# A change to a kernel

A Trainium2 kernel in Tile for eight cores. Each change is traced through the code before it is run; then its result is given, and at the end why.

## The inputs

From the reference program:

~~~python
D_MODEL = 1024
BATCH = 1
SEQ = 512
DEPTH = 1
N_HEADS_A = 8
HEAD_DIM = 64
WIDTH_A = N_HEADS_A * HEAD_DIM
KV_RANK = 128
IDX_HEADS = 8
IDX_DIM = 64
TOPK_MAX = 256
N_HEADS_B = 8
WIDTH_B = N_HEADS_B * HEAD_DIM
BLOCK_Q = 128
N_BUCKETS = 32
MAX_EXACT = N_BUCKETS // 2
MAX_DISTANCE = 128
ATTN_SCALE = HEAD_DIM ** -0.5
IDX_SCALE = (IDX_HEADS ** -0.5) * (IDX_DIM ** -0.5)
N_GROUPS = 4
EXPERTS_PER_GROUP = 8
N_EXPERTS = N_GROUPS * EXPERTS_PER_GROUP
D_EXPERT = 256
TOP_K_INNER = 2
PLE_DIM = 256
EPS = 1e-6
_COLS = [
    ("q_a", WIDTH_A),
    ("c_kv", KV_RANK),
    ("q_idx", IDX_HEADS * IDX_DIM),
    ("k_idx", IDX_DIM),
    ("w_idx", IDX_HEADS),
    ("qkv_b", 3 * WIDTH_B),
    ("gate_a", D_MODEL),
    ("gate_b", D_MODEL),
]
IN_COLS = sum(c for _, c in _COLS)
kernel_name = "hybrid_dsa_stickbreak_hmoe_block"
_drawn_inputs = setup_float32
def setup_float32(seed: int = 0) -> dict:
    key = jax.random.key(0)
    ks = jax.random.split(key, 24)
    f32 = jnp.float32
    def nrm(k, shape, fan_in):
        return jax.random.normal(k, shape, f32) * (fan_in ** -0.5)
    def gain(k, shape):
        return 1.0 + 0.05 * jax.random.normal(k, shape, f32)
    return {
        "x": jax.random.normal(ks[0], (BATCH, SEQ, D_MODEL), f32),
        "p": jax.random.normal(ks[1], (DEPTH, BATCH, SEQ, PLE_DIM), f32),
        "attn_norm": gain(ks[2], (DEPTH, D_MODEL)),
        "w_in": nrm(ks[3], (DEPTH, D_MODEL, IN_COLS), D_MODEL),
        "kv_norm": gain(ks[4], (DEPTH, KV_RANK)),
        "w_uk": nrm(ks[5], (DEPTH, N_HEADS_A, KV_RANK, HEAD_DIM), KV_RANK),
        "w_uv": nrm(ks[6], (DEPTH, N_HEADS_A, KV_RANK, HEAD_DIM), KV_RANK),
        "rel_bias": 0.5 * jax.random.normal(ks[7], (N_BUCKETS, N_HEADS_A), f32),
        "w_branch_a": nrm(ks[8], (DEPTH, WIDTH_A, D_MODEL), WIDTH_A),
        "w_branch_b": nrm(ks[9], (DEPTH, WIDTH_B, D_MODEL), WIDTH_B),
        "w_out": nrm(ks[10], (DEPTH, D_MODEL, D_MODEL), D_MODEL),
        "ffn_norm": gain(ks[11], (DEPTH, D_MODEL)),
        "w_r1": nrm(ks[12], (DEPTH, D_MODEL, N_GROUPS), D_MODEL),
        "b_r1": 0.01 * jax.random.normal(ks[13], (DEPTH, N_GROUPS), f32),
        "w_r2": nrm(ks[14], (DEPTH, N_GROUPS, D_MODEL, EXPERTS_PER_GROUP), D_MODEL),
        "b_r2": 0.01 * jax.random.normal(ks[15], (DEPTH, N_GROUPS, EXPERTS_PER_GROUP), f32),
        "w_gate": nrm(ks[16], (DEPTH, N_EXPERTS, D_MODEL, D_EXPERT), D_MODEL),
        "w_up": nrm(ks[17], (DEPTH, N_EXPERTS, D_MODEL, D_EXPERT), D_MODEL),
        "w_down": nrm(ks[18], (DEPTH, N_EXPERTS, D_EXPERT, D_MODEL), D_EXPERT),
        "ple_norm": gain(ks[19], (DEPTH, D_MODEL)),
        "w_ple_gate": nrm(ks[20], (DEPTH, D_MODEL, D_MODEL), D_MODEL),
        "w_ple": nrm(ks[21], (DEPTH, PLE_DIM, D_MODEL), PLE_DIM),
        "final_norm": gain(ks[22], (D_MODEL,)),
    }
def setup_float32(seed=0):
    import zlib
    import numpy as np
    out = dict(_drawn_inputs(seed))
    spreads = {}
    factors = {'kv_norm': 3.131, 'b_r1': 8.0, 'b_r2': 6.96, 'ple_norm': 18.36}
    for name, (base, spread) in spreads.items():
        noise = np.random.default_rng([zlib.crc32(name.encode()), seed]).standard_normal(out[name].shape)
        drawn = base * np.exp(spread * noise) if base else spread * noise
        out[name] = jnp.asarray(drawn.astype(out[name].dtype))
    for name, factor in factors.items():
        out[name] = (out[name] * factor).astype(out[name].dtype)
    return out
def setup_inputs():
    return {k: jnp.asarray(v).astype(jnp.bfloat16) for k, v in setup_float32(0).items()}
~~~

## The kernel

This version passes the check below. Parts that the changes do not touch are left out, as marked.

~~~python
import math
import ml_dtypes
import numpy as np
import concourse.bass as bass
from concourse import mybir
from concourse.bass import AP
from concourse.libnrt import PhysicalAddress, get_dma_mask_from_physical, logical_to_physical_core_id
F32, BF, F16 = mybir.dt.float32, mybir.dt.bfloat16, mybir.dt.float16
ALU, ACTF, AX = mybir.AluOpType, mybir.ActivationFunctionType, mybir.AxisListType
CHIP = [list(range(8))]
EPS = 1e-6
BIG = 1e30
FAR = 2.0**100
class Exchanges:
    def __init__(self, tc, bufs, stream):
        self.tc, self.names = tc, list(bufs)
        self.ctx = tc.collective(replica_groups=CHIP, shared_outs=list(bufs.values()), sems=len(bufs), stream=stream)
        self.cc = self.ctx.__enter__()
    def _send(self, name, dst, src, **pattern):
        sem = self.cc.sems[self.names.index(name)]
        inc = self.cc.remote_dma_broadcast_einops(dst, src, remote_sem=sem, **pattern)
        self.cc.wait_inc(sem, inc, acquire=[dst])
    def gather(self, name, dst, src, pattern="R p f -> S p R f"):
        self._send(name, dst, src, repeat=pattern)
    def scatter(self, name, dst, src):
        self._send(name, dst, src, rearrange="R P S F -> S P R F")
    def to_first(self, waits, pieces):
        for arm in self.tc.SwitchCoreId([mybir.EngineType.Pool]):
            rank, node = arm.logical % 8, arm.node_id_4
            chip = [logical_to_physical_core_id(arm.logical - rank + r, node, trn_type="TRN2") for r in range(8)]
            masks = [get_dma_mask_from_physical(core, chip[0]) for core in chip]
            pa = PhysicalAddress.from_phys(chip[0], node_id=node)
            def wait(name, n, dst):
                if rank == 0:
                    self.cc.wait_inc(self.cc.sems[self.names.index(name)], n * sum(bin(m).count("1") for m in masks), acquire=[dst])
            for w in waits[:-1]:
                wait(*w)
            for name, slots, src in pieces:
                self.cc.remote_dma(
                    slots(rank), src, remote_sem=self.cc.sems[self.names.index(name)], pid=pa.pnc, routing_id=pa.rid,
                    dma_engine_mask=masks[rank],
                )
            for w in waits[-1:]:
                wait(*w)
    def close(self):
        self.ctx.__exit__(None, None, None)
def input_shard_spec():
    return {}
def _bucket(d):
    if d < 16:
        return max(d, 0)
    return min(31, 16 + int(math.log(d / 16) / math.log(8.0) * 16 + 1e-9))
SHARE = {}
for _group in (
    "wbb wpg", "sgx x1q", "wac wd", "wg wple", "hta ym", "rel3 xT", "kta selT0", "rw x1", "widx yr",
    "hl x3", "hg az0 oex x1p", "junk az1 sg3", "sp0 ple", "r2n selTx", "rel1 x1g thx", "tb hidx", "pown hidTx", "qt ybm", "qlo yam", "kb h2", "qb y", "s1 junk4", "hh x3g", "wuk h3", "cta th0",
    "ct th1", "cmask pT3", "sp1 hid0", "rel2 hid1", "vt pT2", "wqkv oe0", "x2 sgo xp", "wba sel", "wout xg", "ukt selT1",
):
    for _name in _group.split():
        SHARE[_name] = _group.split()[0]
class Packer:
    def __init__(self):
        self.cols, self.at, self.n = [], {}, 0
    def add(self, name, a):
        full = np.zeros((128, a.shape[1]), np.float32)
        full[: a.shape[0]] = a
        self.at[name] = (self.n, a.shape[1])
        self.cols.append(full)
        self.n += a.shape[1]
    def array(self, dtype):
        return np.concatenate(self.cols, 1).astype(dtype)
def _tables():
    p = np.arange(128)
    ce, cb, cf = Packer(), Packer(), Packer()
    ce.add("ident", np.eye(128))
    cb.add("negtri", -(p[:, None] >= p[None, :]).astype(np.float32))
    cb.add("negone", -np.ones((128, 128)))
    for i in (1, 2, 3):
        for seg in (0, 1):
            if i == 1 and seg == 1:
                continue
            m = np.zeros((128, 128))
            for j in range(16):
                m[64 * seg + 16 * (i - 1) + j, 8 * j + np.arange(8)] = 1
            cb.add("rsel%d%d" % (i, seg), m)
    cb.add("iota", np.tile(np.arange(128) + 1, (128, 1)))
    q = p % 64
    cb.add("tri64", (q[:, None] < q[None, :]).astype(np.float32))
    cb.add("one64", np.ones((128, 128)))
    cf.add("neghalf", -0.5 * np.ones((128, 8)))
    cf.add("ident32", np.eye(128))
    cf.add("jmask", (p[:, None] % 16 == np.arange(16)[None, :]).astype(np.float32))
    cf.add("bi", (q[:, None] // 16 == np.arange(4)[None, :]).astype(np.float32))
    cf.add("ones", np.ones((128, 128)))
    cf.add("pair", (q[:, None] == q[None, :]).astype(np.float32))
    cf.add("quad", (p[:, None] % 32 == p[None, :] % 32).astype(np.float32))
    key = np.arange(256)
    cm = np.full((8, 112, 256), -BIG, np.float32)
    neg0 = np.zeros((8, 128, 128), np.float32)
    for c in range(8):
        for i in (1, 2, 3):
            for seg in (0, 1):
                if i == 1 and seg == 1:
                    continue
                for j in range(16):
                    k = key + 256 * seg
                    cm[c, 64 * seg + 16 * (i - 1) + j] = np.where(k <= 128 * i + 16 * c + j, -1e-30 * k, -BIG)
        neg0[c] = np.where(np.arange(128)[None, :] <= 16 * c + p[:, None] // 8, 0.0, -BIG)
    oh = np.zeros((32, 384), np.float32)
    for v in range(384):
        d = 256 - v
        if d >= 0:
            oh[_bucket(d), v] += 1
            oh[31, v] -= 1
    return ce, cb, cf, cm, neg0, oh
def kernel(tc, ins, outs):
    nc = tc.nc
    out = outs[0]
    pool = tc.sbuf_pool(name="sb", bufs=1)
    psum = tc.psum_pool(name="ps", bufs=1)
    with pool as sb, psum as pp, tc.manual_schedule():
        _body(tc, nc, ins, out, sb, pp)
def _body(tc, nc, ins, out, sb, pp):
    V, S, G, T, SP = nc.vector, nc.scalar, nc.gpsimd, nc.tensor, nc.sync
    def st(name, shape, dt=BF):
        return sb.tile(shape, dt, name=name, tag=SHARE.get(name, name))
    def pt(bank, name, shape, dt=F32):
        return pp.tile(shape, dt, name=name, tag="bank%d" % bank)
    def mm(o, l, r, start=True, stop=True):
        T.matmul(o, lhsT=l, rhs=r, start=start, stop=stop)
    BFN = ml_dtypes.bfloat16
    ce_, cb_, cf_, cm_, neg0_, oh_ = _tables()
    cet = nc.inline_tensor(ce_.array(BFN), name="ce_table")
    cbt = nc.inline_tensor(cb_.array(BFN), name="cb_table")
    cft = nc.inline_tensor(cf_.array(np.float32), name="cf_table")
    cmt = nc.inline_tensor(cm_.reshape(896, 256), name="cm_table")
    ngt = nc.inline_tensor(neg0_.reshape(1024, 128).astype(BFN), name="neg0_table")
    oht = nc.inline_tensor(oh_.astype(BFN), name="oh_table")
    ce = st("ce", [128, ce_.n])
    cb = st("cb", [128, cb_.n])
    cf = st("cf", [128, cf_.n], F32)
    def B(name, p0=0, p1=128):
        pk, tile_ = (ce_, ce) if name in ce_.at else (cb_, cb)
        a, n = pk.at[name]
        return tile_[p0:p1, a : a + n]
    n1 = cf_.at["pair"][0]
    def C(name, p0=0, p1=128):
        a, n = cf_.at[name]
        return cf[p0:p1, a : a + n]
    zz = st("zz", [128, 512])
    V.memset(zz[:], 0.0)
    def warm(n, bank=7, cols=512):
        w = pt(bank, "warm", [128, 512])
        for _ in range(n):
            mm(w[:, 0:cols], zz[:, 0:128], zz[:, 0:cols])
    def zero(bank, n):
        mm(bank[:, 0:n], zz[:, 0:128], zz[:, 0:n], True, False)
    def flat(ap):
        return ap.rearrange("p a b -> p (a b)")
    kta = st("kta", [128, 8, 64], F32)
    hta = st("hta", [128, 8, 8, 64])
# ... lines 162 to 165 left out
    ca = st("ca", [128, 8, 4], F32)
    early = Exchanges(tc, {
        "kta": kta[:], "hta": hta[:], "cta": cta[:], "obx": obx[:], "sgx": sgx[:], "h2a0": h2a[:, 0], "ca": ca[:], "h2a1": h2a[:, 1],
    }, "early")
# ... lines 170 to 172 left out
    win = ins["w_in"][0].rearrange("(k p) n -> p k n", p=128)
    SP.dma_start(out=ce[:], in_=cet[:])
    gn = st("gn", [8, 3, 128])
    S.dma_start(out=gn[:, 0], in_=ins["attn_norm"][0].rearrange("(k p) -> k p", p=128))
    SP.dma_start(out=cf[:, 0:n1], in_=cft[:, 0:n1])
    widx = st("widx", [128, 8, 584])
    SP.dma_start(out=widx[:, :, 512:584], in_=win[:, :, 1152:1224])
    pid = SP.partition_id()
    pidS = S.partition_id()
    x2 = st("x2", [64, 1024])
    for i in range(4):
        e, pe = (SP, pid) if i % 2 == 0 else (S, pidS)
        e.dma_start(out=x2[16 * i : 16 * i + 16], in_=xo[bass.ds(pe, 1), i].rearrange("o j d -> (o j) d"))
    cmask = st("cmask", [112, 256], F32)
    SP.dma_start(out=cmask[:], in_=cmt[bass.ds(pid * 112, 112)])
    for q in range(4):
        SP.dma_start(out=widx[:, 2 * q : 2 * q + 2, 0:512], in_=win[:, 2 * q : 2 * q + 2, 640:1152])
    SP.dma_start(out=cf[:, n1:], in_=cft[:, n1:])
    rb = st("rb", [32, 8])
    SP.dma_start(out=rb[:], in_=ins["rel_bias"][:])
    oh = st("oh", [32, 272])
    SP.dma_start(out=oh[:], in_=oht[:, bass.ds(pid * -16 + 112, 272)])
    wqkv = st("wqkv", [128, 8, 3, 64])
    def load_qkv(s):
        SP.dma_start(out=wqkv[:, :, s], in_=win[:, :, bass.ds(pid * 64 + (1224 + 512 * s), 64)])
    load_qkv(0)
    def tick(dst):
        V.tensor_copy(out=dst, in_=zz[0:1, 0:1])
    def after(dst, src):
        G.tensor_copy(out=dst, in_=src)
    def power(dst):
        a, _ = cf_.at["neghalf"]
        G.tensor_tensor(out=dst, in0=dst, in1=cf[0 : dst.shape[0], a : a + dst.shape[1]], op=ALU.pow)
    def rstd(dst, src, n):
        V.tensor_scalar(out=dst, in0=src, scalar1=1.0 / n, scalar2=EPS, op0=ALU.mult, op1=ALU.add)
        power(dst)
    m64 = st("m64", [1, 1], F32)
    G.memset(m64[:], -64.0)
# ... lines 211 to 215 left out
    gcol = st("gcol", [128, 1, 8], F32)
    pg = pt(0, "pg", [128, 8], BF)
    T.transpose(out=pg[:], in_=gn[:, 0], identity=B("ident", 0, 8)[:, 0:8])
    V.tensor_copy(out=gcol[:, 0], in_=pg[:])
    hg = st("hg", [128, 8, 64], F32)
    hl = st("hl", [128, 8, 2, 64])
    px = pt(1, "px", [128, 8, 64], BF)
    for k in range(8):
        T.transpose(out=px[:, k], in_=x2[:, 128 * k : 128 * k + 128], identity=B("ident", 0, 64)[:, 0:64])
# ... lines 225 to 229 left out
    S.activation(out=junk[:], in_=x2[:], func=ACTF.Square, accum_out=ss2[:])
# ... lines 231 to 237 left out
        S.copy(out=hl[:, ks, 0], in_=hg[:, ks])
# ... lines 239 to 249 left out
    S.copy(out=rbc[:], in_=prb[:])
# ... lines 251 to 259 left out
    bd = nc.dram_tensor("bias_rows", [128, 288], BF)
# ... lines 261 to 263 left out
    def project_q(k):
        for m in range(4):
            mm(pq[:, m], widx[:, k, 128 * m : 128 * m + 128], hl[:, k], False, k == 7 and m == 3)
# ... lines 267 to 273 left out
    S.copy(out=qlo[:], in_=pq[:, :, 1])
    G.tensor_copy(out=wqkv[0:1, 0, 1, 0:1], in_=hh[0:1, 0, 0:1])
# ... lines 276 to 282 left out
    G.dma_start(out=r1n[:], in_=ins["w_r1"][0].rearrange("(k p) g -> k p g", p=128))
    G.dma_start(out=r2n[:], in_=ins["w_r2"][0].rearrange("g (k p) e -> (g k) p e", p=128))
    G.dma_start(out=gn[:, 1], in_=ins["ffn_norm"][0].rearrange("(k p) -> k p", p=128))
    G.dma_start(out=gn[:, 2], in_=ins["ple_norm"][0].rearrange("(k p) -> k p", p=128))
    G.dma_start(out=neg0[:], in_=ngt[bass.ds(pidG * 128, 128)])
    G.dma_start(out=brt[:, 0:4], in_=ins["b_r1"][0:1].to_broadcast([128, 4]))
    G.dma_start(out=brn[:], in_=ins["b_r2"].rearrange("o g e -> o (g e)").to_broadcast([128, 32]))
    po_ = ins["p"][0, 0].rearrange("(i c j) d -> c i j d", i=4, c=8)
    G.dma_start(out=pown[:], in_=po_[bass.ds(pidG, 1)].rearrange("o i j d -> (o i) j d"))
# ... lines 292 to 294 left out
    for q in range(4):
        SP.dma_start(out=wac[:, 2 * q : 2 * q + 2], in_=win[:, 2 * q : 2 * q + 2, 0:640])
    wg = st("wg", [128, 8, 256])
    SP.dma_start(out=wg[:], in_=win[:, :, bass.ds(pid * 256 + 2760, 256)])
    gkv = st("gkv", [64, 128])
    SP.dma_start(out=gkv[:], in_=ins["kv_norm"][0:1].to_broadcast([64, 128]))
    SP.dma_start(out=cb[:], in_=cbt[:])
    qt = st("qt", [128, 4, 4, 16], F32)
    V.tensor_tensor(
# ... lines 304 to 311 left out
    def relu_scores(i):
        w = 128 * (i + 1)
        pr = pt(3 - i, "pr", [128, w])
        for e in range(2):
            h = slice(64 * e, 64 * e + 64)
            mm(pr[h], flat(qt[h, i]), ktv[h, 0 : i + 1])
        rels[i] = st("rel%d" % i, [128, w], F32)
        S.activation(out=rels[i][:], in_=pr[:], func=ACTF.Relu)
# ... lines 320 to 339 left out
        for _, seg, sw in [s for s in segs if s[0] == i]:
# ... lines 341 to 345 left out
    S.copy(out=s0[:], in_=psc[:])
    S.copy(out=bs[:], in_=pb[:])
    SP.dma_start(out=AP(bd, 0, [[288, 8], [8 * 288 + 1, 16], [1, 272]]), in_=bs[:].unsqueeze(1).to_broadcast([8, 16, 272]))
    s1 = st("s1", [112, 256], F32)
    top = st("top", [112, 128], F32)
    def topk(a, b, hooks={}):
        for r in range(a, b):
            src = psc if r == 0 else s1
            V.max(out=top[:, 8 * r : 8 * r + 8], in_=src[:])
            if r < 15:
                V.match_replace(out=s1[:], in_to_replace=top[:, 8 * r : 8 * r + 8], in_values=src[:], imm_value=-3e38)
            for dst in hooks.get(r, ()):
                tick(dst)
    wuk = st("wuk", [128, 8, 64])
    wuv = st("wuv", [128, 8, 64])
# ... lines 361 to 372 left out
    for n in range(2):
        SP.dma_start(out=xr[64 * n : 64 * n + 64], in_=x2[:, 512 * n : 512 * n + 512])
    SP.dma_start(out=wuk[:], in_=ins["w_uk"][0].rearrange("h c d -> c h d"))
    SP.dma_start(out=wuv[:], in_=ins["w_uv"][0].rearrange("h c d -> c h d"))
    for q in range(2):
        SP.dma_start(out=wbb[:, 4 * q : 4 * q + 4], in_=wbv[:, 4 * q : 4 * q + 4])
    for q in range(2):
        SP.dma_start(out=wba[:, 2 * q : 2 * q + 2], in_=wav[:, 2 * q : 2 * q + 2])
    SP.dma_start(out=tb[:], in_=AP(bd, 16, [[288, 128], [1, 256]]))
    def load_out(q):
        SP.dma_start(out=wout[:, 2 * q : 2 * q + 2], in_=wov[:, 2 * q : 2 * q + 2])
    for q in range(2):
        load_out(q)
    wgu = st("wgu", [128, 4, 8, 512])
    def load_gu(g, s, half=None, on=None):
        src = ins[("w_gate", "w_up")[s]][0].rearrange("(g c) (k p) f -> c g p k f", c=8, p=128)
        for hf in (0, 1) if half is None else (half,):
            ks = slice(4 * hf, 4 * hf + 4)
            first = wgu[0:1, g, 4 * hf, 256 * s : 256 * s + 1]
            if on is None:
                tick(first)
            else:
                after(first, on)
            SP.dma_start(out=wgu[:, g, ks, 256 * s : 256 * s + 256], in_=src[bass.ds(pid, 1), g, :, ks].rearrange("o p k f -> (o p) k f"))
    hn = hta[:].rearrange("p r k (i j) -> p k i r j", i=4)
    pqk = pt(0, "pqk", [128, 512])
# ... lines 399 to 401 left out
    def project_v(a, b):
        for k in range(a, b):
            mm(pv[:], wqkv[:, k, 2], hn[:, k], k == 0, k == 7)
    qb = st("qb", [64, 512])
    kb = st("kb", [64, 512])
    S.mul(out=qb[:], in_=pqk[0:64], mul=0.125)
    S.copy(out=kb[:], in_=pqk[64:128])
# ... lines 409 to 420 left out
    def gate_columns(s, k0, k1):
        if k0 == 0:
            pgas.append(pt((0, 5)[s], "pga", [128, 8, 64]))
        for k in range(k0, k1):
            mm(pgas[s][:], wg[:, k, 128 * s : 128 * s + 128], hta[:, :, k], k == 0, k == 7)
    gate_columns(0, 0, 8)
    def sp_abs(j):
        S.activation(out=azt[j][:], in_=pz[j][:], func=ACTF.Abs)
    def sp_relu(j):
        S.activation(out=spt[j][:, 0], in_=pz[j][:], func=ACTF.Relu)
    def sp_exp(j):
        S.activation(out=azt[j][:], in_=azt[j][:], func=ACTF.Exp, scale=-1.0)
    def sp_ln(j):
        S.activation(out=spt[j][:, 1], in_=azt[j][:], func=ACTF.Ln, bias=1.0)
        G.affine_select(
            out=spt[j][:, :, 0:128], in_=spt[j][:, :, 0:128], pattern=[[0, 2], [1, 128]], compare_op=ALU.is_gt, fill=0.0, base=0,
            channel_multiplier=-1,
        )
    def cum(j, blocks=None):
        for j2 in blocks or range(3, j - 1, -1):
            o = 128 * (j2 - j)
            for s in range(2):
                T.matmul(
                    pz[j][:, o:], lhsT=B("negtri") if j2 == j else B("negone"), rhs=spt[j2][:, s], start=False,
                    stop=j2 == j and s == 1, skip_group_check=True,
                )
    def sp_out(j):
        at[j] = st("a%d" % j, [128, 512 - 128 * j])
        S.activation(out=at[j][:], in_=pz[j][:], func=ACTF.Exp)
        G.affine_select(
            out=at[j][:, 0:128], in_=at[j][:, 0:128], pattern=[[1, 128]], compare_op=ALU.is_gt, fill=0.0, base=0, channel_multiplier=-1
        )
# ... lines 453 to 457 left out
    cto = st("cto", [128, 64])
    pct = pt(7, "pct", [128, 64], BF)
    sp_abs(3)
    sp_abs(2)
    sp_exp(3)
    sp_relu(3)
    S.activation(out=junk3[:], in_=pc[:], func=ACTF.Square, accum_out=ssc[:])
    G.tensor_scalar(out=rc[:], in0=ssc[:], scalar1=1.0 / 128, scalar2=EPS, op0=ALU.mult, op1=ALU.add)
# ... lines 466 to 469 left out
    S.activation(out=cn0[:], in_=pc[:], func=ACTF.Copy, scale=rc[:])
    G.tensor_tensor(out=cn[:], in0=cn0[:], in1=gkv[:], op=ALU.mult)
    sp_ln(2)
    vt = st("vt", [64, 512])
    S.copy(out=vt[:], in_=pv[:])
# ... lines 475 to 477 left out
    S.copy(out=cto[:], in_=pct[:])
# ... lines 479 to 486 left out
    S.copy(out=qat[:], in_=pqa[:])
    puk = pt(7, "puk", [128, 4, 128], BF)
    for m in range(4):
        T.transpose(out=puk[:, m], in_=flat(wuk[:, 2 * m : 2 * m + 2]), identity=B("ident"))
    pvt = pt(1, "pvt", [128, 4, 64], BF)
    for i in range(4):
        T.transpose(out=pvt[:, i], in_=vt[:, 128 * i : 128 * i + 128], identity=B("ident", 0, 64)[:, 0:64])
# ... lines 494 to 501 left out
    G.tensor_copy(out=ct[:], in_=cta[:].rearrange("p r (i j) -> p i r j", i=4))
    ukt = st("ukt", [128, 4, 128])
    S.copy(out=ukt[:], in_=puk[:])
    vb = st("vb", [128, 4, 64])
    S.copy(out=vb[:], in_=pvt[:])
# ... lines 507 to 510 left out
    for e in range(2):
# ... lines 512 to 514 left out
        pabs.append(pab)
    pcn = pt(7, "pcn", [128, 4, 128], BF)
    for i in range(4):
        T.transpose(out=pcn[:, i], in_=flat(ct[:, i]), identity=B("ident"))
# ... lines 519 to 529 left out
    def gate_tanh(s):
        S.activation(out=sgo[:, :, s], in_=pgas[s][:], func=ACTF.Tanh, scale=0.5)
    def logits(i):
        w = 128 * (i + 1)
        pl = pt((2, 3, 6, 4)[i], "pl%d" % i, [128, w])
        mm(pl[:], flat(qab[:, i]), ct[:, 0 : i + 1].rearrange("p i r j -> p (i r j)"), True, False)
        if i == 0:
            mm(pl[:], B("ident"), tb[:, 128:256], False, False)
            mm(pl[:], B("ident"), neg0[:], False, True)
        else:
            mm(pl[:, w - 256 : w], B("ident"), tb[:], False, False)
        pls[i] = pl
    def masked(i):
        mine = [s for s in segs if s[0] == i]
        for n, (_, seg, sw) in enumerate(mine):
            mm(pls[i][:, 256 * seg : 256 * seg + sw], B("rsel%d%d" % (i, seg), 0, 112), negm[:, 0:sw], False, n == len(mine) - 1)
    prs, sms, nms = {}, {}, {}
    def rowmax(i):
        nms[i] = st("nm%d" % i, [128, 1], F32)
        V.tensor_reduce(out=nms[i][:], in_=pls[i][:], axis=AX.X, op=ALU.max, negate=True)
    def expo(i):
        w = 128 * (i + 1)
        prs[i] = st("p%d" % i, [128, w])
        sms[i] = st("sm%d" % i, [128, 1], F32)
        S.activation(out=prs[i][:], in_=pls[i][:], func=ACTF.Exp, bias=nms[i][:], accum_out=sms[i][:])
    ot = st("ot", [128, 8, 4, 16])
    ptrs, pTs, pots = {}, {}, {}
    def norm(i):
        V.reciprocal(out=sms[i][:], in_=sms[i][:])
        V.tensor_scalar(out=prs[i][:], in0=prs[i][:], scalar1=sms[i][:], scalar2=None, op0=ALU.mult)
    def trans(i):
        if i % 2:
            ptrs[i] = pt((0, 6, 0, 4)[i], "ptr", [128, 7, 128], BF)
        else:
            ptrs[i] = ptrs[i + 1]
        for b in range(i + 1):
            T.transpose(out=ptrs[i][:, b + (0 if i % 2 else i + 2)], in_=prs[i][:, 128 * b : 128 * b + 128], identity=B("ident"))
    def evict(i, copy):
        pTs[i] = st("pT%d" % i, [128, i + 1, 128])
        o = 0 if i % 2 else i + 2
        copy(out=pTs[i][:], in_=ptrs[i][:, o : o + i + 1])
    def values(i):
        if i % 2:
            pots[i // 2] = pt((2, 3)[i // 2], "pot", [128, 2, 16, 8])
        pot = pots[i // 2][:, i % 2]
        for b in range(i + 1):
            mm(flat(pot), cnat[:, b], pTs[i][:, b], b == 0, b == i)
    psm = pt(5, "psm", [128, 432], BF)
    pwr = psm[:, 0:304].rearrange("p (c k) -> p c k", k=8)
    for c in range(2):
# ... lines 580 to 594 left out
    S.copy(out=obs[:], in_=po[:].rearrange("p (i c j) -> p c i j", i=4, c=8))
# ... lines 596 to 600 left out
    S.copy(out=small[:], in_=psm[:])
# ... lines 602 to 632 left out
    for gain, v, n in ((gbc, ins["ffn_norm"][0], 2), (gfin, ins["final_norm"], 4)):
        SP.dma_start(
            out=gain[:], in_=v.rearrange("(n f) -> n f", n=n).unsqueeze(1).to_broadcast([n, 128 // n, 1024 // n]),
        )
    load_gu(1, 0, None, sgo[0:1, 7, 1, 0:1])
    G.tensor_copy(out=brt[:, 4:36].rearrange("p (e g) -> p g e", g=4), in_=brn[:].rearrange("p (g e) -> p g e", g=4))
    G.tensor_scalar(out=brt[:, 36:40], in0=brt[:, 0:4], scalar1=FAR, scalar2=None, op0=ALU.mult)
# ... lines 640 to 642 left out
    G.tensor_scalar(out=wrg[:, :, 36:40], in0=wrg[:, :, 0:4], scalar1=FAR, scalar2=None, op0=ALU.mult)
    pyb = pt(1, "pyb", [128, 8, 64])
    def heads_b(r0, r1_):
        for r in range(r0, r1_):
            for h in range(8):
                mm(pyb[:, r], wbb[:, h, 128 * r : 128 * r + 128], obx[:, h], h == 0, h == 7)
# ... lines 649 to 663 left out
    def branch_b(hf):
        hs = slice(4 * hf, 4 * hf + 4)
        V.scalar_tensor_tensor(out=ybm[:, hs], in0=sgx[:, 8 + 4 * hf : 12 + 4 * hf], scalar=1.0, in1=pyb[:, hs], op0=ALU.add, op1=ALU.mult)
    def merge():
        for r in range(8):
            for n in range(2):
                mm(px1[64 * n : 64 * n + 64], yam[:, r], wout[:, r, 512 * n : 512 * n + 512], r == 0, r == 7)
# ... lines 671 to 711 left out
        S.activation(out=junk4[:, cs], in_=x1[:, cs], func=ACTF.Square, accum_out=r1_ss[:, q : q + 1])
        V.tensor_copy(out=xT[:, 2 * q : 2 * q + 2].rearrange("p m n t -> p m (n t)"), in_=ptx[:])
    x1g = st("x1g", [128, 256], F32)
    G.tensor_tensor(out=x1g[:], in0=x1[:, 256:], in1=gbc[:, 256:], op=ALU.mult)
    for q in range(2):
        mm(pss[:], C("pair"), r1_ss[:, q : q + 1], q == 0, q == 1)
    r1 = st("r1", [128, 1], F32)
    rstd(r1[:], pss[:], 1024)
    h2 = st("h2", [128, 512])
    def gather_h2(q):
        early.gather("h2a%d" % q, h2a[:, q], h2[:, 256 * q : 256 * q + 256])
    V.scalar_tensor_tensor(out=h2[:, 0:256], in0=x1[:, 0:256], scalar=r1[:], in1=gbc[:, 0:256], op0=ALU.mult, op1=ALU.mult)
    gather_h2(0)
    S.activation(out=h2[:, 256:], in_=x1g[:], func=ACTF.Copy, scale=r1[:])
    plg = pt(2, "plg", [128, 40])
    for k in (0, 4, 1, 5, 2, 6, 3, 7):
        for dup in range(2):
            mm(plg[64 * dup : 64 * dup + 64], xT[:, k % 4, k // 4], wrg[:, k], k == 0, k == 7)
    lg = st("lg", [128, 40], F32)
    V.scalar_tensor_tensor(out=lg[:], in0=plg[:], scalar=r1[:], in1=brt[:], op0=ALU.mult, op1=ALU.add)
    ngm = st("ngm", [128, 2], F32)
    V.tensor_reduce(out=ngm[:, 0:1], in_=lg[:, 36:40], axis=AX.X, op=ALU.max, negate=True)
    em = st("em", [128, 4, 8], F32)
    V.scalar_tensor_tensor(
        out=em[:], in0=lg[:, 36:40].unsqueeze(2).to_broadcast([128, 4, 8]), scalar=ngm[:, 0:1],
        in1=lg[:, 4:36].rearrange("p (e g) -> p g e", g=4), op0=ALU.add, op1=ALU.add,
    )
    V.tensor_reduce(out=ngm[:, 1:2], in_=lg[:, 0:4], axis=AX.X, op=ALU.max, negate=True)
    ge = st("ge", [128, 4], F32)
    gs = st("gs", [128, 1], F32)
    S.activation(out=ge[:], in_=lg[:, 0:4], func=ACTF.Exp, bias=ngm[:, 1:2], accum_out=gs[:])
    emf = flat(em[:])
    t8 = st("t8", [128, 8], F32)
    V.max(out=t8[:], in_=emf)
    nb = st("nb", [128, 1], F32)
    V.tensor_scalar(out=nb[:], in0=t8[:, 0:1], scalar1=t8[:, 1:2], scalar2=-0.5, op0=ALU.add, op1=ALU.mult)
    ew = st("ew", [128, 32], F32)
    S.activation(out=ew[:], in_=emf, func=ACTF.Tanh, bias=nb[:])
    V.reciprocal(out=gs[:], in_=gs[:])
    tm = st("tm", [128, 32], F32)
    V.tensor_scalar(out=tm[:], in0=emf, scalar1=t8[:, 1:2], scalar2=gs[:], op0=ALU.is_ge, op1=ALU.mult)
    cm = st("cm", [128, 8, 4], F32)
    V.scalar_tensor_tensor(
        out=cm[:].rearrange("p c g -> p g c"), in0=ew[:].rearrange("p (g c) -> p g c", g=4), scalar=1.0,
        in1=tm[:].rearrange("p (g c) -> p g c", g=4), op0=ALU.add, op1=ALU.mult,
    )
    early.scatter("ca", ca[:], cm[:])
    gather_h2(1)
    early.close()
    for s in range(2):
        load_gu(3, s, None, cm[0:1, 0, 0:1])
    warm(12)
    V.tensor_scalar(out=msk[:, 0:8], in0=ca[:], scalar1=0.0, scalar2=None, op0=ALU.is_gt)
    for g in range(4):
        SP.dma_start(out=wd[:, g], in_=wdv[bass.ds(pid, 1), g].rearrange("o p k f -> (o p) k f"))
    SP.dma_start(out=wple[:], in_=ins["w_ple"][0].rearrange("(k p) n -> p k n", p=128))
    def load_pg(q):
        SP.dma_start(out=wpg[:, 2 * q : 2 * q + 2], in_=wpv[:, 2 * q : 2 * q + 2])
    load_pg(0)
    load_pg(2)
    load_pg(1)
    def count_before():
        ppos = pt(4, "ppos", [128, 9, 4])
        mm(ppos[:], B("tri64", 0, 64), msk[0:64], True, False)
        for r in range(8):
            mm(ppos[:, r + 1 :], B("one64", 0, 64), msk[0:64, r].unsqueeze(1).to_broadcast([64, 8 - r, 4]), False, r == 7)
        return ppos
    def zeroed_pgx():
        pgx = {}
        for kh in range(2):
            for n in range(2):
                pgx[n, kh] = pt((5, 6, 0, 1)[2 * kh + n], "pgx", [128, 2, 256])
                zero(flat(pgx[n, kh][:]), 256)
        return pgx
    def select(slots):
        for r in range(0, 8, 2):
            V.tensor_tensor(
                out=sel[:, r : r + 2].rearrange("p r g s -> p (r g) s"),
                in0=B("iota")[:, 0:64].unsqueeze(1).to_broadcast([128, 8, 64]),
                in1=slots[:, r : r + 2].rearrange("p r g -> p (r g)").unsqueeze(2).to_broadcast([128, 8, 64]),
                op=ALU.is_equal,
            )
    ppos = count_before()
    pgx = zeroed_pgx()
    slot = st("slot", [128, 8, 4], F32)
    V.scalar_tensor_tensor(out=slot[:], in0=ppos[:, 0:8], scalar=1.0, in1=msk[:, 0:8], op0=ALU.add, op1=ALU.mult)
    over, overs, overi = st("over", [1, 4], F32), st("overs", [1, 1], F32), st("overi", [1, 1], mybir.dt.int32)
    S.activation(out=over[:], in_=ppos[0:1, 8], func=ACTF.Relu, bias=m64[:], accum_out=overs[:])
    G.tensor_copy(out=overi[:], in_=overs[:])
    x1q = st("x1q", [128, 2, 256], F32)
    for n in range(2):
        for c in range(2):
            for q in range(2):
                o, i = 32 * (2 * n + c), 64 * n + 32 * q
                S.copy(out=x1q[o : o + 32, q], in_=x1[i : i + 32, 256 * c : 256 * c + 256])
    sel = st("sel", [128, 8, 4, 64])
    select(slot)
    selv = sel[:].rearrange("p r g s -> p r (g s)")
    ctot = st("ctot", [128, 8])
    with nc.allow_low_precision("routing weights feed a bf16 matmul"):
        V.tensor_reduce(out=ctot[:], in_=ca[:], axis=AX.X, op=ALU.add)
    xgy = st("xg", [128, 12, 512])
    xg = xgy[:, 0:4].rearrange("p a b -> p (a b)").rearrange("p (n k s) -> p n k s", n=2, k=4)
    yov = xgy[:, 4:12].rearrange("p a b -> p (a b)").rearrange("p (q r s) -> p q r s", q=2, r=8)
    def gather_tokens(pgx):
        for kh, rs in ((0, range(4)), (1, range(4)), (0, range(4, 8)), (1, range(4, 8))):
            for r in rs:
                for k in range(2):
                    for n in range(2):
                        mm(
                            pgx[n, kh][:, k], h2a[64 * n : 64 * n + 64, kh, r, 128 * k : 128 * k + 128], selv[64 * n : 64 * n + 64, r],
                            False, r == 7 and k == 1,
                        )
            for n in range(2) if r == 7 else ():
                (S.copy if n else V.tensor_copy)(out=xg[:, n, 2 * kh : 2 * kh + 2], in_=pgx[n, kh][:])
    gather_tokens(pgx)
    yr2 = st("yr", [128, 2, 8, 256])
    yall = st("yall", [128, 2, 2, 4, 256])
    G.memset(yall[:], 0.0)
    late = Exchanges(tc, {"yr0": yr2[:, 0], "yr1": yr2[:, 1]}, "late")
    def pair(name, shape, dt=BF):
        return [st(name + "%d" % p, shape, dt) for p in range(2)]
    selTs, cws, ths = pair("selT", [128, 8, 64]), pair("cw", [128, 1], F32), pair("th", [128, 2, 2, 64], F32)
    hids, oes = pair("hid", [128, 2, 2, 64]), pair("oe", [128, 1024])
    def weights_of(p, selT):
        sv = selv[:, :, 128 * p : 128 * p + 128]
        pcw = pt((3, 7)[p], "pcw", [128, 1])
        for r in range(8):
            mm(pcw[:], sv[0:64, r], ctot[0:64, r : r + 1], r == 0, r == 7)
        cw = cws[p]
        V.tensor_scalar(out=cw[:], in0=pcw[:], scalar1=0.25, scalar2=None, op0=ALU.mult)
        pst = pt((4, 6)[p], "pst", [128, 8, 64], BF)
        for r in range(8):
            T.transpose(out=pst[:, r], in_=sv[0:64, r], identity=B("ident", 0, 64)[:, 0:64])
        S.activation(out=selT[:], in_=pst[:], func=ACTF.Copy, scale=cw[:])
    def activate(gate, up, th, hid):
        S.activation(out=th[:], in_=gate, func=ACTF.Tanh, scale=0.5)
        V.scalar_tensor_tensor(out=th[:], in0=th[:], scalar=1.0, in1=gate, op0=ALU.add, op1=ALU.mult)
        V.tensor_tensor(out=hid[:], in0=th[:], in1=up, op=ALU.mult)
    def gate_up(p):
        pgu = pt((2, 5)[p], "pgu", [128, 2, 4, 64])
        zero(pgu[:].rearrange("p e f s -> p (e f s)"), 64)
        for kh in range(2):
            for n in range(2):
                for k in (2 * kh, 2 * kh + 1):
                    for e in range(2):
                        for f in range(4):
                            mm(
                                pgu[:, e, f], wgu[:, 2 * p + e, 4 * n + k, 128 * f : 128 * f + 128],
                                xg[:, n, k, 128 * p + 64 * e : 128 * p + 64 * e + 64], False, (n, k, e, f) == (1, 3, 1, 3),
                            )
        activate(pgu[:, :, 0:2], pgu[:, :, 2:4], ths[p], hids[p])
    def down(p, oe):
        hid = hids[p]
        for n in range(2):
            pdn = pt((0, 1, 3, 4)[2 * p + n], "pdn", [128, 512])
            for f in range(2):
                for e in range(2):
                    mm(pdn[64 * e : 64 * e + 64], hid[:, e, f], wd[:, 2 * p + e, f, 512 * n : 512 * n + 512], f == 0, f == 1)
            for q in range(2):
                (S.copy if n else V.tensor_copy)(out=oe[:, 512 * n + 256 * q : 512 * n + 256 * q + 256], in_=pdn[:, 256 * q : 256 * q + 256])
    def scatter_tokens(py, r, q, p):
        for g in range(4):
            mm(py[32 * g : 32 * g + 32], selTs[p][:, r, 32 * q : 32 * q + 32], oes[p][:, 256 * g : 256 * g + 256], p == 0, p == 1)
    ym2 = st("ym", [128, 2, 8, 256])
    def more_passes():
        selx = flat(sel[:].rearrange("p r g s -> p r (g s)")).rearrange("p (r s) -> p r s", s=128)[:, 0:8]
        xs, xTx = (flat(xgy[:, 2 * a : 2 * a + 2]) for a in range(2))
        selTx, oex = st("selTx", [128, 8, 64]), st("oex", [128, 1024])
        thx, hidx, hidTx = st("thx", [128, 256], F32), st("hidx", [128, 256]), st("hidTx", [128, 256])
        V.tensor_scalar(out=slot[:], in0=slot[:], scalar1=64.0, scalar2=None, op0=ALU.subtract)
        V.memset(ym2[:], 0.0)
        with tc.For_i(0, n_over, 128):
            with tc.For_i(0, 4) as g:
                V.tensor_tensor(
                    out=selx, in0=B("iota").unsqueeze(1).to_broadcast([128, 8, 128]),
                    in1=slot[:, :, bass.ds(g, 1)].to_broadcast([128, 8, 128]), op=ALU.is_equal,
                )
                for n in range(2):
                    hs = slice(64 * n, 64 * n + 64)
                    pxs = pt(5 + n, "pxs", [128, 512])
                    for r in range(8):
                        mm(pxs[:], selx[hs, r], h2a[hs, :, r], r == 0, r == 7)
                    V.tensor_copy(out=xs[:, 512 * n : 512 * n + 512], in_=pxs[:])
                pxt = pt(4, "pxt", [128, 1024], BF)
                for k in range(8):
                    T.transpose(out=pxt[:, 128 * k : 128 * k + 128], in_=xs[:, 128 * k : 128 * k + 128], identity=B("ident"))
                V.tensor_copy(out=xTx, in_=pxt[:])
                pgx_ = pt(2, "pgx_", [128, 512])
                for k in range(8):
                    w = wgu[:, bass.ds(g, 1), k].rearrange("p o c -> p (o c)")
                    mm(pgx_[:], xTx[:, 128 * k : 128 * k + 128], w, k == 0, k == 7)
                activate(pgx_[:, 0:256], pgx_[:, 256:512], thx, hidx)
                pht = pt(3, "pht", [128, 256], BF)
                for f in range(2):
                    T.transpose(out=pht[:, 128 * f : 128 * f + 128], in_=hidx[:, 128 * f : 128 * f + 128], identity=B("ident"))
                V.tensor_copy(out=hidTx[:], in_=pht[:])
                pcw = pt(7, "pcw", [128, 1])
                for r in range(8):
                    mm(pcw[:], selx[0:64, r], ctot[0:64, r : r + 1], r == 0, r == 7)
                V.tensor_scalar(out=cws[0][:], in0=pcw[:], scalar1=0.25, scalar2=None, op0=ALU.mult)
                for n in range(2):
                    pdn = pt(n, "pdn", [128, 512])
                    for f in range(2):
                        w = wd[:, bass.ds(g, 1), f, 512 * n : 512 * n + 512].rearrange("p o c -> p (o c)")
                        mm(pdn[:], hidTx[:, 128 * f : 128 * f + 128], w, f == 0, f == 1)
                    V.tensor_scalar(out=oex[:, 512 * n : 512 * n + 512], in0=pdn[:], scalar1=cws[0][:], scalar2=None, op0=ALU.mult)
                pst = pt(4, "pst", [128, 8, 64], BF)
                for r in range(8):
                    T.transpose(out=pst[:, r], in_=selx[0:64, r], identity=B("ident", 0, 64)[:, 0:64])
                V.tensor_copy(out=selTx[:], in_=pst[:])
                for r in range(8):
                    pyx = pt(5 + r % 2, "pyx", [128, 2, 256])
                    for n in range(2):
                        mm(flat(pyx[64 * n : 64 * n + 64]), selTx[:, r], oex[:, 512 * n : 512 * n + 512])
                    V.tensor_tensor(out=ym2[:, :, r], in0=pyx[:], in1=ym2[:, :, r], op=ALU.add)
            V.tensor_scalar(out=slot[:], in0=slot[:], scalar1=128.0, scalar2=None, op0=ALU.subtract)
        for n in range(2):
            for c in range(2):
                for q in range(2):
                    o, i = 32 * (2 * n + c), 64 * n + 32 * q
                    V.tensor_copy(out=yov[o : o + 32, q], in_=ym2[i : i + 32, c])
    gate_up(0)
    gate_up(1)
    weights_of(0, selTs[0])
    down(0, oes[0])
    n_over = nc.values_load(overi[:], min_val=0, max_val=448, skip_runtime_bounds_check_because="a count of at most 512 tokens, less 64")
    with tc.If(n_over > 0):
        more_passes()
    weights_of(1, selTs[1])
    down(1, oes[1])
    px2 = [pt(5 - q, "px2", [128, 256]) for q in range(2)]
    yrs = [yr2[:, q] for q in range(2)]
    for q in range(2):
        pys = [pt((2, 5, 6, 7, 0, 1, 3, 4)[r], "py", [128, 256]) for r in range(8)]
        for r0 in (0, 4):
            for p in range(2):
                for r in range(r0, r0 + 4):
                    scatter_tokens(pys[r], r, q, p)
            for r in range(r0, r0 + 4):
                (S.copy if r % 2 else V.tensor_copy)(out=ym2[:, q, r], in_=pys[r][:])
        with tc.If(n_over > 0):
            V.tensor_tensor(out=ym2[:, q], in0=ym2[:, q], in1=yov[:, q], op=ALU.add)
        late.scatter("yr%d" % q, yrs[q], ym2[:, q])
    late.close()
    final = Exchanges(tc, {"out%d" % q: yall[:, q] for q in range(2)}, "final")
    after(wpg[0:1, 6, 0:1], ym2[0:1, 1, 7, 0:1])
    load_pg(3)
    ppl = pt(2, "ppl", [128, 2, 256])
    for q in range(2):
        for k in range(2):
            for g in range(4):
                mm(ppl[32 * g : 32 * g + 32, q], pot_[:, k, 32 * q : 32 * q + 32], wple[:, k, 256 * g : 256 * g + 256], k == 0, k == 1)
    ple = st("ple", [128, 2, 256], F32)
    S.mul(out=ple[:], in_=ppl[:], mul=0.5)
    x1p = st("x1p", [128, 2, 256], F32)
    for q in range(2):
        G.tensor_tensor(out=x1p[:, q], in0=x1q[:, q], in1=ple[:, q], op=ALU.add)
    xp = st("xp", [128, 2, 256], F32)
    xb = st("x3g", [128, 2, 256])
    ssq, ss4 = st("ssq", [128, 2], F32), st("ss4", [128, 2], F32)
    r3, r4 = st("r3", [128, 2], F32), st("r4", [128, 2], F32)
    h3 = st("h3", [128, 2, 2, 4, 32])
    sg3 = st("sg3", [128, 2, 256], F32)
    x3 = st("x3", [128, 2, 256], F32)
    y = st("y", [128, 2, 256])
    junkt = junk4[:].rearrange("p (q f) -> p q f", q=2)
    p3s = [pt((7, 0)[q], "p3", [128, 2, 128], BF) for q in range(2)]
    pgts = [pt((6, 3)[q], "pgt", [128, 256]) for q in range(2)]
    psss = [pt((1, 2)[q], "pss3", [128, 2]) for q in range(2)]
    def gather_y(q):
        for r in range(8):
            mm(px2[q][:], B("ident"), yrs[q][:, r], r == 0, r == 7)
    def add_x1(q):
        V.tensor_tensor(out=xb[:, q], in0=px2[q][:], in1=x1q[:, q], op=ALU.add)
        S.activation(out=junkt[:, q], in_=xb[:, q], func=ACTF.Square, accum_out=ssq[:, q : q + 1])
    def add_ple(q):
        V.tensor_tensor(out=xp[:, q], in0=px2[q][:], in1=x1p[:, q], op=ALU.add)
    def turn(q):
        for m in range(2):
            T.transpose(out=p3s[q][:, m], in_=xb[:, q, 128 * m : 128 * m + 128], identity=B("ident"))
    def gain3(q):
        V.tensor_tensor(
            out=h3[:, q], in0=p3s[q][:].rearrange("p m (g t) -> p m g t", g=4),
            in1=wrow[:, 37].rearrange("p (g m) -> p m g", m=2).unsqueeze(3).to_broadcast([128, 2, 4, 32]), op=ALU.mult,
        )
    def norm3(q):
        mm(psss[q][:, 0:1], C("quad"), ssq[:, q : q + 1])
        V.tensor_scalar(out=r3[:, q : q + 1], in0=psss[q][:, 0:1], scalar1=4.0 / 1024, scalar2=4 * EPS, op0=ALU.mult, op1=ALU.add)
        power(r3[:, q : q + 1])
    def gate_y(q, k0, k1):
        for k in range(k0, k1):
            for g in range(4):
                mm(pgts[q][32 * g : 32 * g + 32], h3[:, q, k % 2, k // 2], wpg[:, k, 256 * g : 256 * g + 256], k == 0, k == 7)
    def tanh3(q):
        S.activation(out=sg3[:, q], in_=pgts[q][:], func=ACTF.Tanh, scale=r3[:, q : q + 1])
    def gated(q):
        V.tensor_tensor(out=x3[:, q], in0=sg3[:, q], in1=ple[:, q], op=ALU.mult)
        V.tensor_tensor(out=x3[:, q], in0=x3[:, q], in1=xp[:, q], op=ALU.add)
    def squares4(q):
        S.activation(out=junkt[:, q], in_=x3[:, q], func=ACTF.Square, accum_out=ss4[:, q : q + 1])
    def norm4(q):
        mm(psss[q][:, 1:2], C("quad"), ss4[:, q : q + 1])
        V.tensor_scalar(out=r4[:, q : q + 1], in0=psss[q][:, 1:2], scalar1=1.0 / 1024, scalar2=EPS, op0=ALU.mult, op1=ALU.add)
        power(r4[:, q : q + 1])
        V.tensor_tensor(out=x3[:, q], in0=x3[:, q], in1=gfin[:], op=ALU.mult)
    def finish(q):
        V.tensor_scalar(out=y[:, q], in0=x3[:, q], scalar1=r4[:, q : q + 1], scalar2=None, op0=ALU.mult)
    def sends(q):
        def slots(g, i):
            return lambda rank: yall[16 * rank : 16 * rank + 16, q, i, g]
        return [("out%d" % q, slots(g, i), y[32 * g + 16 * i : 32 * g + 16 * i + 16, q]) for i in range(2) for g in range(4)]
    gather_y(0)
    add_x1(0)
    turn(0)
    add_ple(0)
    gain3(0)
    gather_y(1)
    add_x1(1)
    norm3(0)
    gate_y(0, 0, 6)
    turn(1)
    gate_y(0, 6, 8)
    add_ple(1)
    gain3(1)
    norm3(1)
    gate_y(1, 0, 8)
    tanh3(0)
    gated(0)
    tanh3(1)
    squares4(0)
    gated(1)
    norm4(0)
    squares4(1)
    finish(0)
    final.to_first([], sends(0))
    norm4(1)
    finish(1)
    final.to_first([("out%d" % q, 8, yall[:, q]) for q in range(2)], sends(1))
    final.close()
    ov = out[0].rearrange("(q i p) f -> q p i f", q=2, i=2)
    for q in range(2):
        (S if q else SP).dma_start(out=ov[q], in_=yall[:, q].rearrange("p i g f -> p i (g f)"))
~~~

## The check

Each version is built for the chip and then run in the instruction-level simulator with its race detector on. The run must end, and the outputs must be finite and agree with the reference within bounds. A version can fail by a data race, a semaphore race, a deadlock, NaN or inf, wrong values, a read of memory that it has not written, or a refusal by the build. The simulator fills memory that was never written with NaN and refuses most reads of bytes that still belong to an earlier tile. Tile gives a tile its slot at its first write; tiles of one tag take their slots in the order in which the code first writes them, while other ready work may be reordered; a deadlock over slots is found when the kernel is built.

## Change 1, to the kernel above

~~~diff
--- before.py
+++ after.py
@@ -24,24 +24,19 @@
         self._send(name, dst, src, repeat=pattern)
     def scatter(self, name, dst, src):
         self._send(name, dst, src, rearrange="R P S F -> S P R F")
-    def to_first(self, waits, pieces):
-        for arm in self.tc.SwitchCoreId([mybir.EngineType.Pool]):
+    def per_core(self, engines):
+        for arm in self.tc.SwitchCoreId(engines):
             rank, node = arm.logical % 8, arm.node_id_4
             chip = [logical_to_physical_core_id(arm.logical - rank + r, node, trn_type="TRN2") for r in range(8)]
             masks = [get_dma_mask_from_physical(core, chip[0]) for core in chip]
             pa = PhysicalAddress.from_phys(chip[0], node_id=node)
-            def wait(name, n, dst):
-                if rank == 0:
-                    self.cc.wait_inc(self.cc.sems[self.names.index(name)], n * sum(bin(m).count("1") for m in masks), acquire=[dst])
-            for w in waits[:-1]:
-                wait(*w)
-            for name, slots, src in pieces:
-                self.cc.remote_dma(
-                    slots(rank), src, remote_sem=self.cc.sems[self.names.index(name)], pid=pa.pnc, routing_id=pa.rid,
-                    dma_engine_mask=masks[rank],
-                )
-            for w in waits[-1:]:
-                wait(*w)
+            def send(name, dst, src):
+                sem = self.cc.sems[self.names.index(name)]
+                self.cc.remote_dma(dst, src, remote_sem=sem, pid=pa.pnc, routing_id=pa.rid, dma_engine_mask=masks[rank])
+            def wait(name, dst):
+                sem = self.cc.sems[self.names.index(name)]
+                self.cc.wait_inc(sem, sum(bin(m).count("1") for m in masks), acquire=[dst])
+            yield rank, send, wait
     def close(self):
         self.ctx.__exit__(None, None, None)
 def input_shard_spec():
@@ -826,8 +821,7 @@
                 (S.copy if n else V.tensor_copy)(out=xg[:, n, 2 * kh : 2 * kh + 2], in_=pgx[n, kh][:])
     gather_tokens(pgx)
     yr2 = st("yr", [128, 2, 8, 256])
-    yall = st("yall", [128, 2, 2, 4, 256])
-    G.memset(yall[:], 0.0)
+    yall = [nc.dram_tensor("y_rows%d" % q, [256, 1024], BF) for q in range(2)]
     late = Exchanges(tc, {"yr0": yr2[:, 0], "yr1": yr2[:, 1]}, "late")
     def pair(name, shape, dt=BF):
         return [st(name + "%d" % p, shape, dt) for p in range(2)]
@@ -954,7 +948,7 @@
             V.tensor_tensor(out=ym2[:, q], in0=ym2[:, q], in1=yov[:, q], op=ALU.add)
         late.scatter("yr%d" % q, yrs[q], ym2[:, q])
     late.close()
-    final = Exchanges(tc, {"out%d" % q: yall[:, q] for q in range(2)}, "final")
+    final = Exchanges(tc, {"out%d" % q: yall[q][:] for q in range(2)}, "final")
     after(wpg[0:1, 6, 0:1], ym2[0:1, 1, 7, 0:1])
     load_pg(3)
     ppl = pt(2, "ppl", [128, 2, 256])
@@ -1017,10 +1011,7 @@
         V.tensor_tensor(out=x3[:, q], in0=x3[:, q], in1=gfin[:], op=ALU.mult)
     def finish(q):
         V.tensor_scalar(out=y[:, q], in0=x3[:, q], scalar1=r4[:, q : q + 1], scalar2=None, op0=ALU.mult)
-    def sends(q):
-        def slots(g, i):
-            return lambda rank: yall[16 * rank : 16 * rank + 16, q, i, g]
-        return [("out%d" % q, slots(g, i), y[32 * g + 16 * i : 32 * g + 16 * i + 16, q]) for i in range(2) for g in range(4)]
+    slots = [yall[q][:].rearrange("(i r j) (g f) -> r g i j f", i=2, r=8, g=4) for q in range(2)]
     gather_y(0)
     add_x1(0)
     turn(0)
@@ -1044,11 +1035,16 @@
     norm4(0)
     squares4(1)
     finish(0)
-    final.to_first([], sends(0))
+    for rank, send, _ in final.per_core([mybir.EngineType.Pool]):
+        send("out0", slots[0][rank], y[:, 0])
     norm4(1)
     finish(1)
-    final.to_first([("out%d" % q, 8, yall[:, q]) for q in range(2)], sends(1))
+    for rank, send, wait in final.per_core([mybir.EngineType.Pool, mybir.EngineType.SP]):
+        if rank == 0:
+            wait("out0", yall[0][:])
+            SP.dma_start(out=out[0, 0:256], in_=yall[0][:])
+        send("out1", slots[1][rank], y[:, 1])
+        if rank == 0:
+            wait("out1", yall[1][:])
+            SP.dma_start(out=out[0, 256:512], in_=yall[1][:])
     final.close()
-    ov = out[0].rearrange("(q i p) f -> q p i f", q=2, i=2)
-    for q in range(2):
-        (S if q else SP).dma_start(out=ov[q], in_=yall[:, q].rearrange("p i g f -> p i (g f)"))
~~~

### Trace

1. The diff, hunk by hunk.
- `Exchanges.to_first` becomes the generator `per_core(engines)`. It yields `rank`, a `send` closure and a `wait` closure for each arm. The multiplier `n` leaves the wait count.
- `yall` changes from an SBUF tile `[128, 2, 2, 4, 256]` to two DRAM tensors `y_rows0/1` of `[256, 1024]` BF, and `G.memset(yall[:], 0.0)` is removed.
- `final` registers `yall[q][:]` under `out0` and `out1`.
- `sends` is replaced by `slots[q]`, a view `r g i j f`.
- The tail has one send per core per q, where there were eight. Waits and output DMAs happen only in the arm with rank 0, and SP joins the second switch.
- The unconditional `ov` DMAs on SP and S are removed.

2. Does the index map still deliver each row? Source `y[:, q]` is 128 partitions of 256. Partition 32g+16i+j comes from `p3s`/`pgts` groups `32 * g`, and the old piece was `y[32 * g + 16 * i : ... + 16, q]`.
- The new view splits rows as (i=2, r=8, j=16) and columns as (g=4, f=256), so `slots[q][rank]` is `[4, 2, 16, 256]` with strides 256, 131072, 1024, 1.
- Trip g=0, i=0, j=0, rank 0: partition 0 to row 0, columns 0-255.
- Middle, rank 3, g=2, i=1, j=5: partition 85 to row 128+48+5=181, columns 512-767.
- Last, rank 7, g=3, i=1, j=15: partition 127 to row 255, columns 768-1023.

The old path put partition 16·rank+j, slot (q, i, g) into output row 256q+128i+16·rank+j. For the middle case with q=0 that is 128+48+5=181. The maps agree, and the 8 cores cover 8·128·256 = 262144 = 256·1024 elements once each. No destination byte has two writers.

3. Are source and destination shapes compatible? The source is `[128, 256]`, the destination `[4, 2, 16, 256]`; both hold 32768 elements in the same flattened order. The kernel already relies on differing dimension structure in plain DMAs: `gain[:]` is loaded from an AP of `[n, 128 // n, 1024 // n]`. Whether `remote_dma` flattens likewise is not shown by a printed line; the Trainium skill does not say. The SBUF side steps partitions through dim 0 only, so the rule that an SBUF operand's partitions come from its leading dimension holds. The strided dimensions lie in DRAM, where any step addresses properly, and the last dimension is contiguous, 512 B per run.

4. Semaphore counts. Formerly each core made 8 sends per q, and core 0 waited for `8 * sum(popcount(masks))`, so one send raises the semaphore by the popcount of its mask. Now core r makes one send per q with `dma_engine_mask=masks[rank]`, and `wait` asks for `sum(bin(m).count("1") for m in masks)`. Eight cores at one send each give exactly that sum.

Could the destination's outer dimension of 4 reduce the increments? The DMA page has software descriptor generation post from every engine whatever the shape; the mask names the engines here, and the old pieces of outer size 16 counted by mask as well. No printed line ties the count to the shape. `out0` and `out1` use different semaphores, so q=1 increments cannot satisfy the q=0 wait. The full count therefore means all pieces have landed.

5. Does the output DMA run after the data? In the rank 0 arm: `wait("out0", yall[0][:])` on Pool with `acquire=[dst]`, then `SP.dma_start(out=out[0, 0:256], in_=yall[0][:])`. The reader is on a different engine. The acquire names the bytes of `yall[0]` as written by the wait, so Tile sees a read after write from Pool to SP and emits the semaphore. Both engines are listed in `SwitchCoreId`, so both have that arm. The old code had the same kind of edge, from a Pool wait to an SP or S read outside the switch. The read covers all 256 rows, all written according to step 2. The second wait and DMA use `yall[1]`.

6. Can the arms deadlock? Pool on core 0 runs: send out0, `power` of `norm4(1)`, wait out0, send out1, wait out1. Cores 1 to 7 run: send out0, `power`, send out1, with no wait. Their sends do not need anything that core 0 issues after it has opened `final`. Hence core 0's wait for out0 needs seven sends that are unconditional plus its own, already issued earlier in queue order. Its out1 wait follows its own out1 send. V's `finish(1)` needs `power(r4[:, 1:2])`, which precedes the switch on Pool. No cycle appears.

7. Source lifetime: `send("out0", ..., y[:, 0])` may be in flight while `finish(1)` writes `y[:, 1]`. These are bytes 0-511 and 512-1023 of each partition, disjoint. Nothing writes `y` after that.

8. The removed memset. It gave non-first cores something finite to read from `yall`. Those cores now never read `y_rows`, so no never-written bytes are read there. On core 0 the memset also ordered nothing that remains: a fresh DRAM tensor has no earlier accessor, so remote writes into it cannot meet an older local access. SBUF shrinks by 2·2·4·256·2 = 8192 bytes a partition, and tag `yall` has no `SHARE` entry, so no slot chain changes.

9. The removed output writes. Formerly every core wrote `out`, zeros on cores 1 to 7. Now only the rank 0 arm writes it, and elsewhere `out` stays unwritten, which the simulator fills with NaN. Does the check look there? The passing version left zeros there, which cannot agree with the reference, so those copies are not compared one by one. A sum over cores would accept zeros and reject NaN, and no printed line excludes it; the name `to_first` and the single writer make reading only the first core likelier. This remains a risk, not a shown fault.

10. Is a DRAM destination legal for the collective? DMA reaches HBM, and the hang-debugging page speaks of a remote DMA into HBM, so the hardware path exists. `shared_outs` and `remote_dma` were given only SBUF APs in the printed code. Whether they take an `nc.dram_tensor` without a special address space is not printed. The output write itself is `[256, 1024]` to `[256, 1024]`, rows contiguous, in bounds at 0:256 and 256:512 of 512.

11. Weighing: indices, counts, order and lifetimes all close. The riskiest new access is SP's read of `yall[q]` in DRAM that other cores wrote, closed by `self.cc.wait_inc(sem, sum(...), acquire=[dst])`. Left open are mainly the builder's acceptance of a DRAM shared output and the unwritten `out` on cores 1 to 7. A pass is forecast, with a build refusal the next likeliest and NaN after it.

Verdict before the run: it passes the check (chance of passing: 66 in 100).

### Result

The version passed the check.

## Why change 1 passed

A near version produced NaN or inf:

~~~text
concourse.bass_interp.WorkerFailure: Worker process crashed during simulation: 2 (exit code 1), 3 (exit code 1), 4 (exit code 1), 5 (exit code 1), 6 (exit code 1), 7 (exit code 1), 8 (exit code 1)
Worker 2 raised bass_rust.NonfiniteError: y_rows0 has 262144 nan elements, 100%
(The other workers' errors are in this exception's `raised`, and on stderr.)
~~~

From that version to this one (the hunks that bear on the fault; one other is left out):

~~~diff
--- before.py
+++ after.py
@@ -25,22 +25,17 @@
     def scatter(self, name, dst, src):
         self._send(name, dst, src, rearrange="R P S F -> S P R F")
-    def to_first(self, waits, pieces):
-        for arm in self.tc.SwitchCoreId([mybir.EngineType.Pool]):
+    def per_core(self, engines):
+        for arm in self.tc.SwitchCoreId(engines):
             rank, node = arm.logical % 8, arm.node_id_4
             chip = [logical_to_physical_core_id(arm.logical - rank + r, node, trn_type="TRN2") for r in range(8)]
             masks = [get_dma_mask_from_physical(core, chip[0]) for core in chip]
             pa = PhysicalAddress.from_phys(chip[0], node_id=node)
-            def wait(name, n, dst):
-                if rank == 0:
-                    self.cc.wait_inc(self.cc.sems[self.names.index(name)], n * sum(bin(m).count("1") for m in masks), acquire=[dst])
-            for w in waits[:-1]:
-                wait(*w)
-            for name, slots, src in pieces:
-                self.cc.remote_dma(
-                    slots(rank), src, remote_sem=self.cc.sems[self.names.index(name)], pid=pa.pnc, routing_id=pa.rid,
-                    dma_engine_mask=masks[rank],
-                )
-            for w in waits[-1:]:
-                wait(*w)
+            def send(name, dst, src):
+                sem = self.cc.sems[self.names.index(name)]
+                self.cc.remote_dma(dst, src, remote_sem=sem, pid=pa.pnc, routing_id=pa.rid, dma_engine_mask=masks[rank])
+            def wait(name, dst):
+                sem = self.cc.sems[self.names.index(name)]
+                self.cc.wait_inc(sem, sum(bin(m).count("1") for m in masks), acquire=[dst])
+            yield rank, send, wait
     def close(self):
         self.ctx.__exit__(None, None, None)
@@ -1043,9 +1036,15 @@
     squares4(1)
     finish(0)
-    final.to_first([], sends(0))
+    for rank, send, _ in final.per_core([mybir.EngineType.Pool]):
+        send("out0", slots[0][rank], y[:, 0])
     norm4(1)
     finish(1)
-    final.to_first([("out%d" % q, 1, yall[q][:]) for q in range(2)], sends(1))
+    for rank, send, wait in final.per_core([mybir.EngineType.Pool, mybir.EngineType.SP]):
+        if rank == 0:
+            wait("out0", yall[0][:])
+            SP.dma_start(out=out[0, 0:256], in_=yall[0][:])
+        send("out1", slots[1][rank], y[:, 1])
+        if rank == 0:
+            wait("out1", yall[1][:])
+            SP.dma_start(out=out[0, 256:512], in_=yall[1][:])
     final.close()
-    for q in range(2):
-        (S if q else SP).dma_start(out=out[0, 256 * q : 256 * q + 256], in_=yall[q][:])
~~~

The easiest place to break was the read of `yall[q]`, now a DRAM tensor whose copies on cores 1 to 7 nothing ever writes. Every `remote_dma` targets `pa`, which is built from `chip[0]`, so all eight cores' rows land on the first core only. The passing kernel before the change also read its buffer on every core, but `G.memset(yall[:], 0.0)` had filled it.

The near version read it after the switch on every core: `(S if q else SP).dma_start(out=out[0, 256 * q : 256 * q + 256], in_=yall[q][:])`. Its message, `y_rows0 has 262144 nan elements, 100%`, counts 256·1024, the whole tensor. Seven of eight workers, 2 to 8, crashed, so the missing one is likely the first core. The simulator's NaN fill of unwritten memory decides the case.

In this version both reads stand under `if rank == 0:` in the loop over the arms of `final.per_core`, so no other core reads `y_rows`. On the first core, `wait("out0", yall[0][:])` declares the summed mask count with `acquire=[dst]`. SP's later read waits for that count. One send per core per q supplies it, and the pieces cover all 262144 elements.

The trace in hindsight. The forecast was right. Step 8 decided it: with the memset gone, cores 1 to 7 "now never read `y_rows`".

Step 6 is false where it lists "wait out0, send out1, wait out1" as things Pool runs on core 0. `wait_inc` without `block_collective=True` executes nothing there; SP's reads of the acquired buffers wait. Step 5 has the same slip in "from Pool to SP", and again for the old code in "from a Pool wait to an SP or S read": the reading engine waits for the count itself. Absence of a cycle still holds.

The pass settles, for the simulator, step 9's doubt about unwritten `out` on cores 1 to 7, step 10's about a DRAM shared output, and the guesses of steps 3 and 4 on shape and increments. No deciding line was left out.

To carry over. When a gather's receive buffer loses its initial fill and only one core is sent the data, check that every read of that buffer sits in that core's arm, after a wait that acquires it.
